# A change to a kernel

A Trainium2 kernel in Tile for eight cores. Each change is traced through the code before it is run; then its result is given, and at the end why.

## The inputs

From the reference program:

~~~python
D_MODEL = 2048
BATCH = 1
SEQ = 256
DEPTH = 1
GRID_W = 64
NA_HEADS = 8
NA_HEAD_DIM = 128
NA_WIDTH = NA_HEADS * NA_HEAD_DIM
NA_MAX_ROWS = 8
NA_COLS = 16
S5_GROUP = 16
S5_GROUPS = 64
S5_WIDTH = S5_GROUP * S5_GROUPS
S5_STATE = 64
D_FF = 256 * (-(-8 * D_MODEL // (3 * 256)))
IN_COLS = 3 * NA_WIDTH + S5_WIDTH + 2 * D_MODEL
LN_EPS = 1e-5
DEEPNORM_ALPHA = (2.0 * DEPTH) ** 0.25
DEEPNORM_BETA = (8.0 * DEPTH) ** -0.25
kernel_name = "hybrid_natten_s5_gated_deepnorm"
_drawn_inputs = setup_float32
def setup_float32(seed: int = 0) -> dict:
    key = jax.random.key(0)
    ks = jax.random.split(key, 32)
    f32 = jnp.float32
    L = DEPTH
    nrm = lambda k, shape, sc: jax.random.normal(k, shape, f32) * sc
    n = jnp.arange(S5_STATE, dtype=f32)
    return {
        "x": nrm(ks[0], (BATCH, SEQ, D_MODEL), 1.0),
        "w_in": nrm(ks[1], (L, D_MODEL, IN_COLS), D_MODEL ** -0.5),
        "b_gate": nrm(ks[2], (L, 2 * D_MODEL), 0.02),
        "na_rpb": nrm(ks[3], (L, NA_HEADS, 2 * NA_MAX_ROWS - 1, 2 * NA_COLS - 1), 0.1),
        "w_na_out": nrm(ks[4], (L, NA_WIDTH, D_MODEL), NA_WIDTH ** -0.5),
        "s5_a_re": -0.5 + nrm(ks[5], (L, 2, S5_GROUPS, S5_STATE), 0.01),
        "s5_a_im": math.pi * n + nrm(ks[6], (L, 2, S5_GROUPS, S5_STATE), 0.01),
        "s5_log_dt": jax.random.uniform(ks[7], (L, 2, S5_GROUPS), f32, math.log(1e-3), math.log(1e-1)),
        "s5_b_re": nrm(ks[8], (L, 2, S5_GROUPS, S5_STATE, S5_GROUP), (2 * S5_GROUP) ** -0.5),
        "s5_b_im": nrm(ks[9], (L, 2, S5_GROUPS, S5_STATE, S5_GROUP), (2 * S5_GROUP) ** -0.5),
        "s5_c_re": nrm(ks[10], (L, 2, S5_GROUPS, S5_GROUP, S5_STATE), (2 * S5_STATE) ** -0.5),
        "s5_c_im": nrm(ks[11], (L, 2, S5_GROUPS, S5_GROUP, S5_STATE), (2 * S5_STATE) ** -0.5),
        "s5_d": nrm(ks[12], (L, S5_GROUPS, S5_GROUP), 1.0),
        "w_glu": nrm(ks[13], (L, S5_WIDTH, S5_WIDTH), S5_WIDTH ** -0.5),
        "b_glu": nrm(ks[14], (L, S5_WIDTH), 0.02),
        "w_s5_out": nrm(ks[15], (L, S5_WIDTH, D_MODEL), S5_WIDTH ** -0.5),
        "w_out": nrm(ks[16], (L, D_MODEL, D_MODEL), DEEPNORM_BETA * D_MODEL ** -0.5),
        "ln1_g": 1.0 + nrm(ks[17], (L, D_MODEL), 0.02),
        "ln1_b": nrm(ks[18], (L, D_MODEL), 0.02),
        "w_ffn_gate": nrm(ks[19], (L, D_MODEL, D_FF), D_MODEL ** -0.5),
        "w_ffn_up": nrm(ks[20], (L, D_MODEL, D_FF), D_MODEL ** -0.5),
        "w_ffn_down": nrm(ks[21], (L, D_FF, D_MODEL), DEEPNORM_BETA * D_FF ** -0.5),
        "ln2_g": 1.0 + nrm(ks[22], (L, D_MODEL), 0.02),
        "ln2_b": nrm(ks[23], (L, D_MODEL), 0.02),
    }
def setup_float32(seed=0):
    import zlib
    import numpy as np
    out = dict(_drawn_inputs(seed))
    spreads = {}
    factors = {'b_gate': 52.792,
     'na_rpb': 8.0,
     's5_a_re': 64.0,
     's5_a_im': 60.592,
     's5_log_dt': 62.0,
     's5_b_re': 64.0,
     's5_b_im': 64.0,
     's5_c_re': 64.0,
     's5_c_im': 64.0,
     'b_glu': 56.612,
     'ln1_g': 2.712,
     'ln1_b': 2.726,
     'ln2_g': 8.015,
     'ln2_b': 8.153}
    for name, (base, spread) in spreads.items():
        noise = np.random.default_rng([zlib.crc32(name.encode()), seed]).standard_normal(out[name].shape)
        drawn = base * np.exp(spread * noise) if base else spread * noise
        out[name] = __import__('jax').numpy.asarray(drawn.astype(out[name].dtype))
    for name, factor in factors.items():
        out[name] = (out[name] * factor).astype(out[name].dtype)
    return out
def setup_inputs():
    return {k: jnp.asarray(v).astype(jnp.bfloat16) for k, v in setup_float32(0).items()}
~~~

## The kernel

This version passes the check below. Parts that the changes do not touch are left out, as marked.

~~~python
import math
import concourse.bass as bass
import concourse.tile as tile
from concourse import mybir
ALL = ("core_a", "core_b", "hbm")
BF = mybir.dt.bfloat16
F32 = mybir.dt.float32
I32 = mybir.dt.int32
AF = mybir.ActivationFunctionType
OP = mybir.AluOpType
ALPHA = 2.0 ** 0.25
EPS = 1e-5
PI = math.pi
MAGIC = 12582912.0
TWO_PI_HI = 6.28125
TWO_PI_LO = 2.0 * math.pi - 6.28125
def input_shard_spec():
    return {
        "na_rpb": (None, ALL, None, None),
        "w_na_out": (None, None, ALL),
        "s5_a_re": (None, None, ALL, None),
        "s5_a_im": (None, None, ALL, None),
# ... lines 23 to 36 left out
def kernel(tc, ins, outs):
    nc = tc.nc
    out = outs[0]
    V, S, G, T, Y = nc.vector, nc.scalar, nc.gpsimd, nc.tensor, nc.sync
# ... lines 41 to 43 left out
    with tc.sbuf_pool(name="base", bufs=1) as pb, tc.psum_pool(name="ps", bufs=8) as pp:
        def bank(shape, dt=F32):
            return pp.tile(shape, dt, name="bk", tag="bk")
        attA = pb.tile([128, 8, 256], BF, name="attA")
        ysA = pb.tile([128, 8, 256], BF, name="ysA")
        ys2A = pb.tile([128, 8, 256], BF, name="ys2A")
        mixA = [pb.tile([128, 8, 256], BF, name=f"mixA{i}") for i in range(2)]
        hA = [pb.tile([128, 8, 258], BF, name=f"hA{i}") for i in range(2)]
        stA = pb.tile([8, 512], F32, name="stA")
        shared = [attA, ysA, ys2A, *mixA, *hA, stA]
        state = {}
        def open_cc(tiles):
            mgr = tc.collective(replica_groups=[list(range(8))], shared_outs=[t[:] for t in tiles], sems=len(tiles))
            cc = mgr.__enter__()
            state.update(mgr=mgr, cc=cc, sems=list(cc.sems))
        def close_cc():
            state["mgr"].__exit__(None, None, None)
        def send(dst_tile, dst, src, pattern, **kw):
            sem = state["sems"].pop(0)
            inc = state["cc"].remote_dma_broadcast_einops(dst, src, remote_sem=sem, repeat=pattern, **kw)
            state["cc"].wait_inc(sem, inc, acquire=[dst_tile[:]])
        def gate(dmas, on):
            for d in dmas:
                tc.add_manual_dep(d.ins, on.ins.name, mybir.DependencyInfo(mybir.DependencyClass.Sync, mybir.DependencyReason.DATA),
                                  reason="weights queue behind the exchange")
        open_cc(shared)
        if True:
            wna = pb.tile([128, 8, 256], BF, name="wna")
            wglu = pb.tile([128, 8, 128], BF, name="wglu")
            wso = pb.tile([128, 8, 256], BF, name="wso")
            wout = pb.tile([128, 16, 256], BF, name="wout")
            wgu = pb.tile([128, 16, 1408], BF, name="wgu")
            ident = pb.tile([128, 128], BF, name="ident")
            rev = pb.tile([128, 128], BF, name="rev")
            ones = pb.tile([128, 128], BF, name="ones")
            onesf = pb.tile([8, 128], F32, name="onesf")
            epst = pb.tile([128, 1], F32, name="epst")
            xown = pb.tile([128, 2, 256], F32, name="xown")
            GA = pb.tile([128, 2, 256], BF, name="GA")
            GS = pb.tile([128, 2, 256], BF, name="GS")
            vt = pb.tile([128, 128], F32, name="vt")
            bgl = pb.tile([128, 5], F32, name="bgl")
# ... lines 86 to 90 left out
            ma = pb.tile([128, 2, 256], BF, name="ma")
            mix = [pb.tile([128, 256], BF, name=f"mix{i}") for i in range(2)]
            with tc.manual_schedule(engines={mybir.EngineType.PE, mybir.EngineType.DVE, mybir.EngineType.Activation, mybir.EngineType.Pool}), tc.sbuf_pool(name="early", bufs=1) as pe:
                wrm = pe.tile([128, 1], F32, name="wrm")
                V.memset(epst[:], EPS)
                S.activation(wrm[:], epst[:], AF.Exp)
                xtok = [pe.tile([128, 2048], BF, name=f"xtok{i}", tag=f"xt{i}") for i in range(2)]
                wu = pe.tile([128, 16, 128], BF, name="wu")
                wq = pe.tile([128, 16, 128], BF, name="wq")
                wk = pe.tile([128, 16, 128], BF, name="wk")
                wv = pe.tile([128, 16, 128], BF, name="wv")
                wga = pe.tile([128, 16, 256], BF, name="wga")
                wgs = pe.tile([128, 16, 256], BF, name="wgs")
                w_in = ins["w_in"]
                def ldw(t, c0, n, k0=0, k1=16):
                    return Y.dma_start(out=t[:, k0:k1], in_=w_in[0, k0 * 128:k1 * 128, bass.ds(pid_sp * n + c0, n)].rearrange("(k p) c -> p k c", p=128))
                arow = pe.tile([128, 128], BF, name="arow")
                V.memset(arow[:], 0.0)
                vrow = pe.tile([128, 128], BF, name="vrow")
                V.memset(vrow[:], 0.0)
                brow = pe.tile([128, 128], BF, name="brow")
                V.memset(brow[:], 0.0)
                wz = pe.tile([128, 512], BF, name="wz")
                V.memset(wz[:], 0.0)
                ldt = pe.tile([128, 8], BF, name="ldt")
                braw = [pe.tile([128, 8, 16], BF, name=f"braw{i}") for i in range(2)]
                crow = [pe.tile([128, 2, 64], BF, name=f"crow{i}") for i in range(2)]
                dcol = pe.tile([128, 1], BF, name="dcol")
                rb = pe.tile([128, 6, 64], BF, name="rb")
# ... lines 120 to 124 left out
                def ldb(E, i, d):
                    E.dma_start(out=braw[i][64 * d:64 * d + 64], in_=ins[("s5_b_re", "s5_b_im")[i]][0, d].rearrange("g s c -> s g c"))
# ... lines 127 to 132 left out
                S.dma_start(out=crow[0][:], in_=ins["s5_c_re"][0].rearrange("d g c s -> (g c) d s"))
                S.dma_start(out=crow[1][:], in_=ins["s5_c_im"][0].rearrange("d g c s -> (g c) d s"))
                ldw(wu, 3072, 128, 0, 8)
                ldw(wu, 3072, 128, 8, 16)
                ldw(wga, 4096, 256, 0, 8)
                ldw(wga, 4096, 256, 8, 16)
                ldw(wq, 0, 128)
                Y.dma_start(out=brow[0:2], in_=ins["b_gate"][0, bass.ds(pid_sp * 256, 256)].rearrange("(k p) -> k p", p=128))
                Y.dma_start(out=brow[2:4], in_=ins["b_gate"][0, bass.ds(pid_sp * 256 + 2048, 256)].rearrange("(k p) -> k p", p=128))
                Y.dma_start(out=brow[4:5], in_=ins["b_glu"][0:1, :])
                rpb = ins["na_rpb"]
                for rr in range(2):
                    base = (5 - rr) * 31 - 48
                    src = bass.AP(rpb[:].tensor, rpb[:].offset + base, [[1, 64], [31, 6], [1, 64]])
                    Y.dma_start(out=rb[64 * rr:64 * rr + 64], in_=src)
                ldw(wk, 1024, 128)
                ldw(wv, 2048, 128)
                Y.dma_start(out=wglu[:], in_=ins["w_glu"][0].rearrange("(k p) c -> p k c", p=128))
                ldw(wgs, 6144, 256, 0, 8)
                ldw(wgs, 6144, 256, 8, 16)
                Y.dma_start(out=wna[:], in_=ins["w_na_out"][0].rearrange("(k p) c -> p k c", p=128))
                Y.dma_start(out=vrow[0:16], in_=ins["ln1_g"][0].rearrange("(k p) -> k p", p=128))
                Y.dma_start(out=vrow[16:32], in_=ins["ln1_b"][0].rearrange("(k p) -> k p", p=128))
                Y.dma_start(out=vrow[32:34], in_=ins["ln1_g"][0, bass.ds(pid_sp * 256, 256)].rearrange("(k p) -> k p", p=128))
                Y.dma_start(out=vrow[34:36], in_=ins["ln1_b"][0, bass.ds(pid_sp * 256, 256)].rearrange("(k p) -> k p", p=128))
                after_ys = [Y.dma_start(out=wso[:], in_=ins["w_s5_out"][0].rearrange("(k p) c -> p k c", p=128)),
                            Y.dma_start(out=wout[:], in_=ins["w_out"][0].rearrange("(k p) c -> p k c", p=128))]
                wg_in, wu_in = ins["w_ffn_gate"][0], ins["w_ffn_up"][0]
                def ldff(w, c0, c1, o, k0=0, k1=16):
                    return Y.dma_start(out=wgu[:, k0:k1, o + c0:o + c1], in_=w[:, c0:c1].rearrange("(k p) c -> p k c", p=128)[:, k0:k1])
# ... lines 163 to 165 left out
                def warm(n, cols=512):
                    w = bank([128, 512])
                    for _ in range(n):
                        T.matmul(w[:, 0:cols], lhsT=wz[:, 0:128], rhs=wz[:, 0:cols], start=True, stop=True)
                exi = pe.tile([128, 59], I32, name="exi")
                ex = pe.tile([128, 59], F32, name="ex")
                lo, hi = slice(0, 64), slice(64, 128)
                G.iota(exi[lo, 0:8], pattern=[[-1, 8]], base=7, channel_multiplier=0)
                G.iota(exi[hi, 0:8], pattern=[[1, 8]], base=0, channel_multiplier=0)
                G.iota(exi[lo, 8:18], pattern=[[1, 10]], base=0, channel_multiplier=0)
                G.iota(exi[hi, 8:18], pattern=[[-1, 10]], base=9, channel_multiplier=0)
                G.iota(exi[lo, 19:27], pattern=[[-1, 8]], base=-1, channel_multiplier=0)
                G.iota(exi[hi, 19:27], pattern=[[1, 8]], base=-8, channel_multiplier=0)
                G.iota(exi[:, 27:59], pattern=[[8, 32]], base=0, channel_multiplier=0)
# ... lines 180 to 182 left out
                nident = pe.tile([128, 128], BF, name="nident")
                G.tensor_scalar(nident[:], ident[:], -1.0, 0.0, OP.mult, OP.add)
                r8m = pe.tile([128, 2, 8, 34], F32, name="r8m")
                G.memset(r8m[:], 0.0)
                Er = pe.tile([128, 2, 8, 34], BF, name="Er")
                Z = pe.tile([128, 2, 8, 34], BF, name="Z")
# ... lines 189 to 194 left out
                am = pe.tile([128, 2, 8], F32, name="am")
                V.tensor_copy(am[:], aps[:, 0:64].rearrange("p (a b) -> p a b", a=2)[:, :, 0:8])
                den = pe.tile([128, 8], F32, name="den")
                d2 = pe.tile([128, 2, 8], F32, name="d2")
                inv = pe.tile([128, 2, 8], F32, name="inv")
                G.tensor_tensor(d2[:], am[:], am[:], OP.mult)
                G.tensor_tensor(den[:], d2[:, 0], d2[:, 1], OP.add)
                bx = pe.tile([128, 2, 8, 16, 8], BF, name="bx", tag="bx")
                G.tensor_copy(bx[:, 0], braw[0][:].unsqueeze(3).to_broadcast([128, 8, 16, 8]))
                G.tensor_copy(bx[:, 1], braw[1][:].unsqueeze(3).to_broadcast([128, 8, 16, 8]))
                dt = pe.tile([128, 8], F32, name="dt")
                S.activation(dt[:], ldt[:], AF.Exp)
                lt = pe.tile([128, 2, 8], F32, name="lt")
                V.tensor_tensor(lt[:, 0], am[:, 0], dt[:], OP.mult)
                V.scalar_tensor_tensor(lt[:, 1], am[:, 1], 1.0 / (2 * PI), dt[:], OP.mult, OP.mult)
                mag = pe.tile([128, 8, 19], F32, name="mag")
# ... lines 211 to 213 left out
                r8 = pe.tile([128, 8], F32, name="r8")
                S.activation(r8[:], lt[:, 0], AF.Exp, scale=8.0)
                SC = 2 * PI * (1 - 1e-6)
                def turns(n, e0, name):
                    a = pe.tile([128, 8, n], F32, name="a" + name)
                    r = pe.tile([128, 8, n], F32, name="r" + name)
                    V.tensor_tensor(a[:], lt[:, 1].unsqueeze(2).to_broadcast([128, 8, n]),
                                    ex[:, e0:e0 + n].unsqueeze(1).to_broadcast([128, 8, n]), OP.mult)
                    V.tensor_scalar(r[:], a[:], MAGIC, -MAGIC, OP.add, OP.add)
                    V.tensor_tensor(a[:], a[:], r[:], OP.subtract)
                    return a, r
                aA, rA = turns(19, 8, "A")
                aB, rB = turns(32, 27, "B")
                xT = pe.tile([128, 16, 256], BF, name="xT")
                def xtr(tt, kh, ev):
                    xps = bank([128, 8, 128], BF)
                    for k in range(8):
                        T.transpose(xps[:, k], xtok[tt][:, kh * 1024 + k * 128:kh * 1024 + (k + 1) * 128], ident[:])
                    ev(xT[:, kh * 8:kh * 8 + 8, tt * 128:(tt + 1) * 128], xps[:])
                snA = pe.tile([128, 8, 19], F32, name="snA")
                rc = pe.tile([128, 8, 32], BF, name="rc")
                rs = pe.tile([128, 2, 8, 32], BF, name="rs")
                lp = pe.tile([128, 2, 8, 8], BF, name="lp")
                lam = pe.tile([128, 2, 8, 11], F32, name="lam")
                pr = [pe.tile([128, 2, 8, 128], BF, name=f"pr{i}") for i in range(2)]
                def prod(i, j, E=V):
                    E.tensor_tensor(pr[i][:, j].rearrange("p g (c t) -> p g c t", t=8), bx[:, j],
                                    lp[:, i].unsqueeze(2).to_broadcast([128, 8, 16, 8]), OP.mult)
# ... lines 242 to 250 left out
                prod(0, 0)
                xtr(1, 0, S.copy)
                prod(1, 1)
                xtr(1, 1, S.copy)
                prod(1, 0)
                V.reciprocal(den[:], den[:])
# ... lines 257 to 261 left out
                cst = pe.tile([128, 2, 8, 16], BF, name="cst")
                for i in range(2):
                    cps = bank([128, 128], BF)
                    T.transpose(cps[:], crow[i][:].rearrange("p d s -> p (d s)"), ident[:])
                    S.activation(cst[:, i], cps[:].rearrange("p (g c) -> p g c", g=8), AF.Copy, scale=1.0 if i == 0 else -1.0)
                cx = [pe.tile([128, 8, 16, 10], BF, name=f"cx{i}", tag=f"xt{i}") for i in range(2)]
                S.activation(rB[:], aB[:], AF.Sin, scale=0.5 * SC)
                G.tensor_copy(cx[1][:], cst[:, 1].unsqueeze(3).to_broadcast([128, 8, 16, 10]))
                G.tensor_copy(cx[0][:], cst[:, 0].unsqueeze(3).to_broadcast([128, 8, 16, 10]))
                fq = pe.tile([128, 2, 2, 8], F32, name="fq")
                F = pe.tile([128, 2, 8], F32, name="F")
# ... lines 273 to 276 left out
                lm = pe.tile([128, 2, 2, 8, 10], F32, name="lm")
                lc = pe.tile([128, 3, 8, 10], BF, name="lc")
                for i in range(2):
                    V.tensor_tensor(lm[:, i], lam[:, :, :, 0:10], F[:, i].unsqueeze(1).unsqueeze(3).to_broadcast([128, 2, 8, 10]), OP.mult)
                def proj(w, cols=slice(0, 128)):
                    ps = bank([128, 256])
                    for k in range(16):
                        T.matmul(ps[:], lhsT=w[:, k, cols], rhs=xT[:, k], start=(k == 0), stop=(k == 15))
                    return ps
                def proj_half(ps, w, cols, h):
                    for k in range(8 * h, 8 * h + 8):
                        T.matmul(ps[:], lhsT=w[:, k, cols], rhs=xT[:, k], start=(k == 0), stop=(k == 15))
                def gtanh(gps, dst, bcol, ft):
                    S.activation(dst[:, ft], gps[:], AF.Tanh, bias=bgl[:, bcol + ft:bcol + ft + 1], scale=0.5)
                def gproj(w, dst, bcol, ft):
                    gtanh(proj(w, slice(ft * 128, ft * 128 + 128)), dst, bcol, ft)
                Pt = pe.tile([128, 2, 8, 128], BF, name="Pt")
                terms = (((0, 0, ident), (1, 1, nident)), ((1, 0, ident), (0, 1, ident)))
                def ptr(o, gh):
                    pps = bank([128, 4, 128])
                    for g4 in range(4):
                        for n, (i, j, idn) in enumerate(terms[o]):
                            T.matmul(pps[:, g4], lhsT=pr[i][:, j, gh * 4 + g4], rhs=idn[:], start=(n == 0), stop=(n == 1))
                    S.copy(Pt[:, o, gh * 4:gh * 4 + 4], pps[:])
                ups = proj(wu)
                uT = pe.tile([128, 256], BF, name="uT")
                S.copy(uT[:], ups[:])
                ptr(0, 0)
                S.activation(rs[:, 0], aB[:], AF.Sin, scale=SC)
                ptr(0, 1)
                ptr(1, 0)
                ptr(1, 1)
                S.activation(rB[:], rB[:], AF.Square)
                S.activation(rs[:, 1], aB[:], AF.Sin, scale=-SC)
                V.tensor_tensor(lc[:, 0], lm[:, 0, 0], lm[:, 1, 1], OP.subtract)
                V.tensor_tensor(lc[:, 1], lm[:, 0, 1], lm[:, 1, 0], OP.add)
                V.scalar_tensor_tensor(lc[:, 2], lm[:, 0, 1], -1.0, lm[:, 1, 0], OP.mult, OP.subtract)
                Vt = pe.tile([128, 2, 16, 8], BF, name="Vt")
                V.transpose(Vt[:].rearrange("p g c t -> p t (g c)"), uT[:].rearrange("p (j t) -> p t j", t=8))
                V.tensor_scalar(rc[:], rB[:], -2.0, 1.0, OP.mult, OP.add)
                def lcx(i):
                    return lc[:, i].unsqueeze(2).to_broadcast([128, 8, 16, 10])
                ct = [pe.tile([128, 8, 16, 10], BF, name=f"ct{i}", tag=("ct0", "ct1", "ct0", "bx")[i]) for i in range(4)]
                CL = [pe.tile([128, 8, 16, 10], BF, name=f"CL{i}") for i in range(2)]
# ... lines 321 to 325 left out
                bz = [[pe.tile([128, 8, 32], BF, name=f"bz{d}{i}") for i in range(2)] for d in range(2)]
# ... lines 327 to 337 left out
                qT = pe.tile([128, 256], BF, name="qT")
                kT = pe.tile([128, 256], BF, name="kT")
                vv = pe.tile([128, 2, 128], BF, name="vv")
                u2 = bank([128, 2, 4, 32], BF)
                for a in range(2):
                    T.transpose(u2[:, a].rearrange("p q k -> p (q k)"), Vt[:, a].rearrange("p c t -> p (c t)"), ident[:])
                aps_g = [bank([128, 256]) for _ in range(2)]
                proj_half(aps_g[0], wga, slice(0, 128), 0)
                U = pe.tile([128, 8, 32], BF, name="U")
                Ur = pe.tile([128, 8, 32], BF, name="Ur")
                S.copy(U[:].rearrange("p (q a) k -> p a q k", a=2), u2[:])
                S.copy(Ur[:].rearrange("p (q a) k -> p a q k", a=2)[:, :, :, ::-1], u2[:])
                Eps = bank([128, 2, 8, 32])
                for d, src in ((0, U), (1, Ur)):
                    h = (lo, hi)[d]
                    for i in range(2):
                        for g in range(8):
                            T.matmul(Eps[h, i, g], lhsT=Pt[:, i, g, h], rhs=src[:, g], start=True, stop=True)
                Eb = pe.tile([128, 2, 8, 32], BF, name="Eb")
                S.copy(Eb[:], Eps[:])
                proj_half(aps_g[1], wga, slice(128, 256), 0)
                proj_half(aps_g[0], wga, slice(0, 128), 1)
                proj_half(aps_g[1], wga, slice(128, 256), 1)
                bps = bank([128, 128], BF)
                T.transpose(bps[:], brow[:], ident[:])
                S.mul(bgl[:], bps[:, 0:5], 0.5)
                S.activation(wrm[:], epst[:], AF.Gelu_apprx_tanh)
                for ft in range(2):
                    gtanh(aps_g[ft], GA, 0, ft)
                qps = proj(wq)
                S.mul(qT[:], qps[:], 128.0 ** -0.5)
                for rr in range(2):
                    h = slice(64 * rr, 64 * rr + 64)
                    G.affine_select(rb[h, :, 0:48], rb[h, :, 0:48], pattern=[[0, 6], [1, 48]], compare_op=OP.is_ge,
                                    fill=-1e30, base=-55, channel_multiplier=1)
                    G.affine_select(rb[h, :, 16:64], rb[h, :, 16:64], pattern=[[0, 6], [-1, 48]], compare_op=OP.is_ge,
                                    fill=-1e30, base=70 - 16, channel_multiplier=-1)
                G.memset(rev[:], 0.0)
                for rr in range(2):
                    h = slice(64 * rr, 64 * rr + 64)
                    G.affine_select(rev[h, h], rev[h, h], pattern=[[1, 64]], compare_op=OP.not_equal,
                                    fill=1.0, base=-63, channel_multiplier=1)
                dmask = pe.tile([128, 32], BF, name="dmask")
                G.memset(dmask[:], 0.0)
                for q in range(4):
                    G.affine_select(dmask[:], dmask[:], pattern=[[-1, 32]], compare_op=OP.not_equal, fill=1.0, base=-32 * q, channel_multiplier=1)
                dcf = pe.tile([128, 1], F32, name="dcf")
                G.tensor_copy(dcf[:], dcol[:])
                sps0 = bank([128, 2, 15, 16])
                for q in range(4):
                    o = slice(32 * q, 32 * q + 32)
                    for a in range(2):
                        g = 2 * q + a
                        for (d, pos, w, e0, st, en) in ((0, 7, 8, 0, True, False), (1, 7, 1, 9, False, True), (1, 0, 7, 2, True, True)):
                            for i in range(2):
                                T.matmul(sps0[o, a, pos:pos + w], lhsT=bz[d][i][:, g], rhs=CL[i][:, g, :, e0:e0 + w].rearrange("p c t -> p t c"),
                                         start=(st and i == 0), stop=(en and i == 1))
                strip = pe.tile([128, 2, 15, 16], BF, name="strip")
                S.copy(strip[:], sps0[:])
                kps = proj(wk)
                S.copy(kT[:], kps[:])
                sps = bank([128, 2, 256])
                for qt in range(2):
                    T.matmul(sps[:, qt], lhsT=qT[:, qt * 128:(qt + 1) * 128], rhs=kT[:], start=True, stop=False)
                    e0 = (2, 0)[qt]
                    T.matmul(sps[:, qt], lhsT=rev[:], rhs=rb[:, e0:e0 + 4].rearrange("p e k -> p (e k)"), start=False, stop=True)
                m1 = pe.tile([128, 2, 8, 32], BF, name="m1", tag="m1")
                m2 = pe.tile([128, 2, 8, 32], BF, name="m2", tag="m2")
                rcb = rc[:].unsqueeze(1).to_broadcast([128, 2, 8, 32])
                V.tensor_tensor(m1[:], Eb[:], rcb, OP.mult)
                V.tensor_tensor(m2[:, 0], Eb[:, 1], rs[:, 0], OP.mult)
                V.tensor_tensor(m2[:, 1], Eb[:, 0], rs[:, 1], OP.mult)
                V.tensor_tensor(Er[:, :, :, 0:32], m1[:], m2[:], OP.add)
                fl = "p a b c -> p (a b c)"
                V.tensor_tensor_scan(Z[:].rearrange(fl)[:, 1:544], r8m[:].rearrange(fl)[:, 0:543], Er[:].rearrange(fl)[:, 0:543], 0.0, OP.mult, OP.add)
                mx = pe.tile([128, 2], F32, name="mx")
                n1 = pe.tile([128, 2, 8, 32], BF, name="n1", tag="m1")
                n2 = pe.tile([128, 2, 8, 32], BF, name="n2", tag="m2")
                SS = pe.tile([128, 2, 8, 32], BF, name="SS")
                V.tensor_tensor(n1[:], Z[:, :, :, 0:32], rcb, OP.mult)
                V.tensor_tensor(n2[:, 0], Z[:, 1, :, 0:32], rs[:, 1], OP.mult)
                V.tensor_tensor(n2[:, 1], Z[:, 0, :, 0:32], rs[:, 0], OP.mult)
                V.tensor_tensor(SS[lo], n1[lo], n2[lo], OP.add)
                V.tensor_tensor(SS[hi][:, :, :, ::-1], n1[hi], n2[hi], OP.add)
                V.scalar_tensor_tensor(strip[:, :, 7], dmask[:].rearrange("p (a c) -> p a c", a=2), dcf[:], sps0[:, :, 7], OP.mult, OP.add)
                yps = bank([128, 2, 128])
                for t in range(8):
                    for q in range(4):
                        o = slice(32 * q, 32 * q + 32)
                        T.matmul(yps[o], lhsT=uT[o, t::8], rhs=strip[o, :, 7 - t:15 - t].rearrange("p a t c -> p a (t c)"),
                                 start=(t == 0), stop=False)
                for i in range(2):
                    for q in range(4):
                        for a in range(2):
                            g = 2 * q + a
                            T.matmul(yps[32 * q:32 * q + 32, a], lhsT=SS[:, i, g], rhs=CL[i][:, g, :, 1:9].rearrange("p c t -> p t c"),
                                     start=False, stop=(i == 1 and a == 1))
                vps = bank([128, 128], BF)
                T.transpose(vps[:], vrow[:], ident[:])
                V.tensor_reduce(mx[:], sps[:], axis=mybir.AxisListType.X, op=OP.max, negate=True)
                Yg = pe.tile([128, 8, 32], BF, name="Yg")
                S.activation(Yg[:].rearrange("p t (a c) -> p a t c", a=2), yps[:].rearrange("p a (t c) -> p a t c", t=8), AF.Gelu_apprx_tanh)
                Yt = pe.tile([128, 32, 8], BF, name="Yt")
                ytr = V.transpose(Yt[:].rearrange("p j t -> p t j"), Yg[:].rearrange("p t c -> p (t c)"))
                send(ysA, ysA[:], Yt[:].rearrange("p j t -> p (j t)"), "R p f -> S p R f")
                gate(after_ys, ytr)
                pex = pe.tile([128, 2, 256], BF, name="pex")
                sm = pe.tile([128, 2], F32, name="sm")
                for qt in range(2):
                    S.activation(pex[:, qt], sps[:, qt], AF.Exp, bias=mx[:, qt:qt + 1], accum_out=sm[:, qt:qt + 1])
                V.reciprocal(sm[:], sm[:])
                dg = pe.tile([128, 2, 128], BF, name="dg")
                for qt in range(2):
                    G.tensor_scalar(dg[:, qt], ident[:], sm[:, qt:qt + 1], 0.0, OP.mult, OP.add)
                for tt in range(2):
                    vps2 = bank([128, 128])
                    for k in range(16):
                        T.matmul(vps2[:], lhsT=xT[:, k, tt * 128:(tt + 1) * 128], rhs=wv[:, k], start=(k == 0), stop=(k == 15))
                    S.copy(vv[:, tt], vps2[:])
                S.copy(vt[:], vps[:])
                ptp = bank([128, 2, 256])
                for kt in range(2):
                    for qt in range(2):
                        T.matmul(ptp[:, kt, qt * 128:(qt + 1) * 128], lhsT=pex[:, qt, kt * 128:(kt + 1) * 128], rhs=dg[:, qt], start=True, stop=True)
                pT = pe.tile([128, 2, 256], BF, name="pT")
                S.copy(pT[:], ptp[:])
                aps2 = bank([128, 256])
                for kt in range(2):
                    T.matmul(aps2[:], lhsT=vv[:, kt], rhs=pT[:, kt], start=(kt == 0), stop=(kt == 1))
                atT = pe.tile([128, 256], BF, name="atT")
                V.tensor_copy(atT[:], aps2[:])
                send(attA, attA[:], atT[:], "R p f -> S p R f")
                zps = bank([128, 256])
                for k in range(8):
                    T.matmul(zps[:], lhsT=wglu[:, k], rhs=ysA[:, k], start=(k == 0), stop=(k == 7))
                zt = pe.tile([128, 256], BF, name="zt")
                S.activation(zt[:], zps[:], AF.Tanh, bias=bgl[:, 4:5], scale=0.5)
                ys2 = pe.tile([128, 256], BF, name="ys2")
                ys2i = V.scalar_tensor_tensor(ys2[:], zt[:], 1.0, ysA[:, bass.ds(pid_v, 1)].rearrange("p a f -> p (a f)"), OP.add, OP.mult)
                send(ys2A, ys2A[:], ys2[:], "R p f -> S p R f")
                gate(after_ys2, ys2i)
                for ft in range(2):
                    G.tensor_copy(hA[ft][:, :, 256:258], vt[:, ft:32:2].rearrange("p (v k) -> p k v", v=2))
                V.tensor_scalar(xown[:], xT[:, bass.ds(pid_v * 2, 2), :], ALPHA, None, OP.mult)
                def naout(ft):
                    ps = bank([128, 256])
                    for k in range(8):
                        T.matmul(ps[:], lhsT=wna[:, k, ft * 128:(ft + 1) * 128], rhs=attA[:, k], start=(k == 0), stop=(k == 7))
                    V.scalar_tensor_tensor(ma[:, ft], GA[:, ft], 1.0, ps[:], OP.add, OP.mult)
                gproj(wgs, GS, 2, 0)
                gproj(wgs, GS, 2, 1)
                naout(0)
                mt = pe.tile([128, 2, 256], BF, name="mt", tag="ct0")
                sops = [bank([128, 256]) for _ in range(2)]
                def s5out(ft):
                    for k in range(8):
                        T.matmul(sops[ft][:], lhsT=wso[:, k, ft * 128:(ft + 1) * 128], rhs=ys2A[:, k], start=(k == 0), stop=(k == 7))
                def mixf(ft):
                    V.scalar_tensor_tensor(mt[:, ft], GS[:, ft], 1.0, sops[ft][:], OP.add, OP.mult)
                    mi = V.scalar_tensor_tensor(mix[ft][:], mt[:, ft], 0.5, ma[:, ft], OP.mult, OP.add)
                    send(mixA[ft], mixA[ft][:], mix[ft][:], "R p f -> S p R f")
                    return mi
                s5out(0)
                mixf(0)
                naout(1)
                s5out(1)
                mi = mixf(1)
            with tc.manual_schedule(engines={mybir.EngineType.PE}), tc.sbuf_pool(name="late", bufs=1, reuse_waits="tile") as pl:
                wz2 = pl.tile([128, 512], BF, name="wz2")
                G.memset(wz2[:], 0.0)
                def warm(n):
                    w = bank([128, 512])
                    for _ in range(n):
                        T.matmul(w[:], lhsT=wz2[:, 0:128], rhs=wz2[:], start=True, stop=True)
                after_act = []
                wdn = [pl.tile([128, 8, 256], BF, name=f"wdn{i}") for i in range(5)]
                wdh = pl.tile([128, 8, 256], BF, name="wdh")
                wdv = ins["w_ffn_down"][0].rearrange("(r j) c -> j r c", r=8)
                after_h.append(Y.dma_start(out=wdh[64:128], in_=wdv[0:64]))
                for i in range(5):
                    (after_h if i < 3 else after_act).append(Y.dma_start(out=wdn[i][:], in_=wdv[64 + i * 128:192 + i * 128]))
                g2 = pl.tile([128, 256], BF, name="g2")
                b2 = pl.tile([128, 256], BF, name="b2")
# ... lines 521 to 523 left out
                h32 = pl.tile([128, 2, 256], F32, name="h32")
                hb = pl.tile([128, 2, 2, 256], BF, name="hb")
                hg = [pl.tile([128, 256], BF, name=f"hg{i}") for i in range(2)]
# ... lines 527 to 542 left out
                strow = pl.tile([1, 512], F32, name="strow")
# ... lines 544 to 546 left out
                actA = [pl.tile([128, 8, 256], BF, name=f"actA{i}") for i in range(5)]
                actH = pl.tile([128, 8, 256], BF, name="actH")
                fsA = [pl.tile([128, 8, 2], F32, name=f"fsA{i}") for i in range(2)]
                finA = [pl.tile([128, 8, 256], BF, name=f"finA{i}") for i in range(2)]
                close_cc()
                open_cc([*actA, actH, *fsA, *finA])
                def tile_lhs(j, r, ph):
                    return wgu[:, 2 * r + ph, j * 128:(j + 1) * 128]
                def mm_half(ps, j, ph):
                    for r in range(8):
                        T.matmul(ps[:], lhsT=tile_lhs(j, r, ph), rhs=hA[ph][:, r], start=(ph == 0 and r == 0), stop=(ph == 1 and r == 7))
                sgt = pl.tile([128, 6, 256], BF, name="sgt")
                def affine(ps):
                    a = pl.tile([128, 256], F32, name="af", tag="af", bufs=3)
                    wg = pl.tile([128, 2], F32, name="wg", tag="wg", bufs=3)
                    V.tensor_copy(wg[:], ps[:, 256:258])
                    V.tensor_tensor(a[:], ps[:, 0:256], rstd[:], OP.mult)
                    V.scalar_tensor_tensor(a[:], nmr[:], wg[:, 0:1], a[:], OP.mult, OP.add)
                    return a, wg
                def silu(a, wg, j):
                    S.activation(sgt[64:128, j], a[0:64], AF.Silu, bias=wg[0:64, 1:2])
                    if j < 5:
                        S.activation(sgt[0:64, j + 1], a[64:128], AF.Silu, bias=wg[64:128, 1:2])
                def up_act(a, wg, slot, p0, p1, dst):
                    return V.scalar_tensor_tensor(dst, a[p0:p1], wg[p0:p1, 1:2], sgt[p0:p1, slot], OP.add, OP.mult)
# ... lines 572 to 577 left out
                nmu = pl.tile([128, 256], F32, name="nmu")
                var = pl.tile([128, 256], F32, name="var")
                msq = pl.tile([128, 256], F32, name="msq")
                rstd = pl.tile([128, 256], F32, name="rstd")
                nmr = pl.tile([128, 256], F32, name="nmr")
# ... lines 583 to 592 left out
                for j in range(2, 11):
# ... lines 594 to 599 left out
                    elif j == 5:
                        silu(a, wg, 5)
                        ah = pl.tile([128, 256], BF, name="ah")
# ... lines 603 to 605 left out
                    else:
                        i = j - 6
                        aa = pl.tile([128, 256], BF, name="aa", tag="aa", bufs=5)
# ... lines 609 to 612 left out
                sqw = pl.tile([128, 1], F32, name="sqw")
                S.activation(sqw[:], sgt[:, 5, 0:1], AF.Sqrt, scale=0.0)
                ha = pl.tile([128, 2, 256], BF, name="ha")
                ht = pl.tile([128, 2, 256], F32, name="ht")
# ... lines 617 to 622 left out
                def down(n, tt, start, stop):
                    gath, w = pend[n]
                    for r in range(8):
                        T.matmul(dps[tt][:], lhsT=gath[:, r, tt * 128:(tt + 1) * 128], rhs=w[:, r],
                                 start=(start and r == 0), stop=(stop and r == 7))
# ... lines 628 to 638 left out
                for tt in range(2):
                    fs = pl.tile([128, 2], F32, name=f"fst{tt}")
                    f = pl.tile([128, 256], F32, name=f"ff{tt}")
                    sq = pl.tile([128, 256], BF, name="sq", tag="sq", bufs=2)
# ... lines 643 to 648 left out
                for tt in range(2):
                    f = ff[tt]
                    tot = pl.tile([128, 2], F32, name=f"tot{tt}")
                    V.tensor_reduce(tot[:], fsA[tt][:].rearrange("p r s -> p s r"), axis=mybir.AxisListType.X, op=OP.add)
                    mu2 = pl.tile([128, 1], F32, name=f"mu2{tt}")
                    v2 = pl.tile([128, 1], F32, name=f"v2{tt}")
# ... lines 655 to 660 left out
                    fin = pl.tile([128, 256], BF, name=f"fin{tt}")
# ... lines 662 to 668 left out
~~~

## The check

Each version is built for the chip and then run in the instruction-level simulator with its race detector on. The run must end, and the outputs must be finite and agree with the reference within bounds. A version can fail by a data race, a semaphore race, a deadlock, NaN or inf, wrong values, a read of memory that it has not written, or a refusal by the build. The simulator fills memory that was never written with NaN and refuses most reads of bytes that still belong to an earlier tile. Tile gives a tile its slot at its first write; tiles of one tag take their slots in the order in which the code first writes them, while other ready work may be reordered; a deadlock over slots is found when the kernel is built.

## Change 1, to the kernel above

~~~diff
--- before.py
+++ after.py
@@ -150,12 +150,12 @@
                 Y.dma_start(out=wglu[:], in_=ins["w_glu"][0].rearrange("(k p) c -> p k c", p=128))
                 ldw(wgs, 6144, 256, 0, 8)
                 ldw(wgs, 6144, 256, 8, 16)
-                Y.dma_start(out=wna[:], in_=ins["w_na_out"][0].rearrange("(k p) c -> p k c", p=128))
                 Y.dma_start(out=vrow[0:16], in_=ins["ln1_g"][0].rearrange("(k p) -> k p", p=128))
                 Y.dma_start(out=vrow[16:32], in_=ins["ln1_b"][0].rearrange("(k p) -> k p", p=128))
                 Y.dma_start(out=vrow[32:34], in_=ins["ln1_g"][0, bass.ds(pid_sp * 256, 256)].rearrange("(k p) -> k p", p=128))
                 Y.dma_start(out=vrow[34:36], in_=ins["ln1_b"][0, bass.ds(pid_sp * 256, 256)].rearrange("(k p) -> k p", p=128))
-                after_ys = [Y.dma_start(out=wso[:], in_=ins["w_s5_out"][0].rearrange("(k p) c -> p k c", p=128)),
+                after_ys = [Y.dma_start(out=wna[:], in_=ins["w_na_out"][0].rearrange("(k p) c -> p k c", p=128)),
+                            Y.dma_start(out=wso[:], in_=ins["w_s5_out"][0].rearrange("(k p) c -> p k c", p=128)),
                             Y.dma_start(out=wout[:], in_=ins["w_out"][0].rearrange("(k p) c -> p k c", p=128))]
                 wg_in, wu_in = ins["w_ffn_gate"][0], ins["w_ffn_up"][0]
                 def ldff(w, c0, c1, o, k0=0, k1=16):
@@ -266,6 +266,9 @@
                     S.activation(cst[:, i], cps[:].rearrange("p (g c) -> p g c", g=8), AF.Copy, scale=1.0 if i == 0 else -1.0)
                 cx = [pe.tile([128, 8, 16, 10], BF, name=f"cx{i}", tag=f"xt{i}") for i in range(2)]
                 S.activation(rB[:], aB[:], AF.Sin, scale=0.5 * SC)
+                S.activation(rB[:], rB[:], AF.Square)
+                S.activation(rs[:, 0], aB[:], AF.Sin, scale=SC)
+                S.activation(rs[:, 1], aB[:], AF.Sin, scale=-SC)
                 G.tensor_copy(cx[1][:], cst[:, 1].unsqueeze(3).to_broadcast([128, 8, 16, 10]))
                 G.tensor_copy(cx[0][:], cst[:, 0].unsqueeze(3).to_broadcast([128, 8, 16, 10]))
                 fq = pe.tile([128, 2, 2, 8], F32, name="fq")
@@ -302,12 +305,9 @@
                 uT = pe.tile([128, 256], BF, name="uT")
                 S.copy(uT[:], ups[:])
                 ptr(0, 0)
-                S.activation(rs[:, 0], aB[:], AF.Sin, scale=SC)
                 ptr(0, 1)
                 ptr(1, 0)
                 ptr(1, 1)
-                S.activation(rB[:], rB[:], AF.Square)
-                S.activation(rs[:, 1], aB[:], AF.Sin, scale=-SC)
                 V.tensor_tensor(lc[:, 0], lm[:, 0, 0], lm[:, 1, 1], OP.subtract)
                 V.tensor_tensor(lc[:, 1], lm[:, 0, 1], lm[:, 1, 0], OP.add)
                 V.scalar_tensor_tensor(lc[:, 2], lm[:, 0, 1], -1.0, lm[:, 1, 0], OP.mult, OP.subtract)
@@ -355,17 +355,19 @@
                             T.matmul(Eps[h, i, g], lhsT=Pt[:, i, g, h], rhs=src[:, g], start=True, stop=True)
                 Eb = pe.tile([128, 2, 8, 32], BF, name="Eb")
                 S.copy(Eb[:], Eps[:])
-                proj_half(aps_g[1], wga, slice(128, 256), 0)
-                proj_half(aps_g[0], wga, slice(0, 128), 1)
-                proj_half(aps_g[1], wga, slice(128, 256), 1)
+                S.activation(wrm[:], epst[:], AF.Gelu_apprx_tanh)
                 bps = bank([128, 128], BF)
                 T.transpose(bps[:], brow[:], ident[:])
                 S.mul(bgl[:], bps[:, 0:5], 0.5)
-                S.activation(wrm[:], epst[:], AF.Gelu_apprx_tanh)
-                for ft in range(2):
-                    gtanh(aps_g[ft], GA, 0, ft)
-                qps = proj(wq)
-                S.mul(qT[:], qps[:], 128.0 ** -0.5)
+                proj_half(aps_g[1], wga, slice(128, 256), 0)
+                proj_half(aps_g[0], wga, slice(0, 128), 1)
+                gtanh(aps_g[0], GA, 0, 0)
+                dmask = pe.tile([128, 32], BF, name="dmask")
+                G.memset(dmask[:], 0.0)
+                for q in range(4):
+                    G.affine_select(dmask[:], dmask[:], pattern=[[-1, 32]], compare_op=OP.not_equal, fill=1.0, base=-32 * q, channel_multiplier=1)
+                dcf = pe.tile([128, 1], F32, name="dcf")
+                G.tensor_copy(dcf[:], dcol[:])
                 for rr in range(2):
                     h = slice(64 * rr, 64 * rr + 64)
                     G.affine_select(rb[h, :, 0:48], rb[h, :, 0:48], pattern=[[0, 6], [1, 48]], compare_op=OP.is_ge,
@@ -377,12 +379,6 @@
                     h = slice(64 * rr, 64 * rr + 64)
                     G.affine_select(rev[h, h], rev[h, h], pattern=[[1, 64]], compare_op=OP.not_equal,
                                     fill=1.0, base=-63, channel_multiplier=1)
-                dmask = pe.tile([128, 32], BF, name="dmask")
-                G.memset(dmask[:], 0.0)
-                for q in range(4):
-                    G.affine_select(dmask[:], dmask[:], pattern=[[-1, 32]], compare_op=OP.not_equal, fill=1.0, base=-32 * q, channel_multiplier=1)
-                dcf = pe.tile([128, 1], F32, name="dcf")
-                G.tensor_copy(dcf[:], dcol[:])
                 sps0 = bank([128, 2, 15, 16])
                 for q in range(4):
                     o = slice(32 * q, 32 * q + 32)
@@ -394,13 +390,8 @@
                                          start=(st and i == 0), stop=(en and i == 1))
                 strip = pe.tile([128, 2, 15, 16], BF, name="strip")
                 S.copy(strip[:], sps0[:])
-                kps = proj(wk)
-                S.copy(kT[:], kps[:])
-                sps = bank([128, 2, 256])
-                for qt in range(2):
-                    T.matmul(sps[:, qt], lhsT=qT[:, qt * 128:(qt + 1) * 128], rhs=kT[:], start=True, stop=False)
-                    e0 = (2, 0)[qt]
-                    T.matmul(sps[:, qt], lhsT=rev[:], rhs=rb[:, e0:e0 + 4].rearrange("p e k -> p (e k)"), start=False, stop=True)
+                qps = proj(wq)
+                S.mul(qT[:], qps[:], 128.0 ** -0.5)
                 m1 = pe.tile([128, 2, 8, 32], BF, name="m1", tag="m1")
                 m2 = pe.tile([128, 2, 8, 32], BF, name="m2", tag="m2")
                 rcb = rc[:].unsqueeze(1).to_broadcast([128, 2, 8, 32])
@@ -432,15 +423,22 @@
                             g = 2 * q + a
                             T.matmul(yps[32 * q:32 * q + 32, a], lhsT=SS[:, i, g], rhs=CL[i][:, g, :, 1:9].rearrange("p c t -> p t c"),
                                      start=False, stop=(i == 1 and a == 1))
-                vps = bank([128, 128], BF)
-                T.transpose(vps[:], vrow[:], ident[:])
-                V.tensor_reduce(mx[:], sps[:], axis=mybir.AxisListType.X, op=OP.max, negate=True)
                 Yg = pe.tile([128, 8, 32], BF, name="Yg")
                 S.activation(Yg[:].rearrange("p t (a c) -> p a t c", a=2), yps[:].rearrange("p a (t c) -> p a t c", t=8), AF.Gelu_apprx_tanh)
                 Yt = pe.tile([128, 32, 8], BF, name="Yt")
                 ytr = V.transpose(Yt[:].rearrange("p j t -> p t j"), Yg[:].rearrange("p t c -> p (t c)"))
                 send(ysA, ysA[:], Yt[:].rearrange("p j t -> p (j t)"), "R p f -> S p R f")
                 gate(after_ys, ytr)
+                proj_half(aps_g[1], wga, slice(128, 256), 1)
+                gtanh(aps_g[1], GA, 0, 1)
+                kps = proj(wk)
+                S.copy(kT[:], kps[:])
+                sps = bank([128, 2, 256])
+                for qt in range(2):
+                    T.matmul(sps[:, qt], lhsT=qT[:, qt * 128:(qt + 1) * 128], rhs=kT[:], start=True, stop=False)
+                    e0 = (2, 0)[qt]
+                    T.matmul(sps[:, qt], lhsT=rev[:], rhs=rb[:, e0:e0 + 4].rearrange("p e k -> p (e k)"), start=False, stop=True)
+                V.tensor_reduce(mx[:], sps[:], axis=mybir.AxisListType.X, op=OP.max, negate=True)
                 pex = pe.tile([128, 2, 256], BF, name="pex")
                 sm = pe.tile([128, 2], F32, name="sm")
                 for qt in range(2):
@@ -454,19 +452,6 @@
                     for k in range(16):
                         T.matmul(vps2[:], lhsT=xT[:, k, tt * 128:(tt + 1) * 128], rhs=wv[:, k], start=(k == 0), stop=(k == 15))
                     S.copy(vv[:, tt], vps2[:])
-                S.copy(vt[:], vps[:])
-                ptp = bank([128, 2, 256])
-                for kt in range(2):
-                    for qt in range(2):
-                        T.matmul(ptp[:, kt, qt * 128:(qt + 1) * 128], lhsT=pex[:, qt, kt * 128:(kt + 1) * 128], rhs=dg[:, qt], start=True, stop=True)
-                pT = pe.tile([128, 2, 256], BF, name="pT")
-                S.copy(pT[:], ptp[:])
-                aps2 = bank([128, 256])
-                for kt in range(2):
-                    T.matmul(aps2[:], lhsT=vv[:, kt], rhs=pT[:, kt], start=(kt == 0), stop=(kt == 1))
-                atT = pe.tile([128, 256], BF, name="atT")
-                V.tensor_copy(atT[:], aps2[:])
-                send(attA, attA[:], atT[:], "R p f -> S p R f")
                 zps = bank([128, 256])
                 for k in range(8):
                     T.matmul(zps[:], lhsT=wglu[:, k], rhs=ysA[:, k], start=(k == 0), stop=(k == 7))
@@ -476,6 +461,26 @@
                 ys2i = V.scalar_tensor_tensor(ys2[:], zt[:], 1.0, ysA[:, bass.ds(pid_v, 1)].rearrange("p a f -> p (a f)"), OP.add, OP.mult)
                 send(ys2A, ys2A[:], ys2[:], "R p f -> S p R f")
                 gate(after_ys2, ys2i)
+                ptp = bank([128, 2, 256])
+                for kt in range(2):
+                    for qt in range(2):
+                        T.matmul(ptp[:, kt, qt * 128:(qt + 1) * 128], lhsT=pex[:, qt, kt * 128:(kt + 1) * 128], rhs=dg[:, qt], start=True, stop=True)
+                pT = pe.tile([128, 2, 256], BF, name="pT")
+                S.copy(pT[:], ptp[:])
+                gs0 = bank([128, 256])
+                proj_half(gs0, wgs, slice(0, 128), 0)
+                aps2 = bank([128, 256])
+                for kt in range(2):
+                    T.matmul(aps2[:], lhsT=vv[:, kt], rhs=pT[:, kt], start=(kt == 0), stop=(kt == 1))
+                atT = pe.tile([128, 256], BF, name="atT")
+                V.tensor_copy(atT[:], aps2[:])
+                send(attA, attA[:], atT[:], "R p f -> S p R f")
+                proj_half(gs0, wgs, slice(0, 128), 1)
+                gtanh(gs0, GS, 2, 0)
+                gproj(wgs, GS, 2, 1)
+                vps = bank([128, 128], BF)
+                T.transpose(vps[:], vrow[:], ident[:])
+                S.copy(vt[:], vps[:])
                 for ft in range(2):
                     G.tensor_copy(hA[ft][:, :, 256:258], vt[:, ft:32:2].rearrange("p (v k) -> p k v", v=2))
                 V.tensor_scalar(xown[:], xT[:, bass.ds(pid_v * 2, 2), :], ALPHA, None, OP.mult)
@@ -484,9 +489,6 @@
                     for k in range(8):
                         T.matmul(ps[:], lhsT=wna[:, k, ft * 128:(ft + 1) * 128], rhs=attA[:, k], start=(k == 0), stop=(k == 7))
                     V.scalar_tensor_tensor(ma[:, ft], GA[:, ft], 1.0, ps[:], OP.add, OP.mult)
-                gproj(wgs, GS, 2, 0)
-                gproj(wgs, GS, 2, 1)
-                naout(0)
                 mt = pe.tile([128, 2, 256], BF, name="mt", tag="ct0")
                 sops = [bank([128, 256]) for _ in range(2)]
                 def s5out(ft):
@@ -498,9 +500,10 @@
                     send(mixA[ft], mixA[ft][:], mix[ft][:], "R p f -> S p R f")
                     return mi
                 s5out(0)
+                naout(0)
                 mixf(0)
+                s5out(1)
                 naout(1)
-                s5out(1)
                 mi = mixf(1)
             with tc.manual_schedule(engines={mybir.EngineType.PE}), tc.sbuf_pool(name="late", bufs=1, reuse_waits="tile") as pl:
                 wz2 = pl.tile([128, 512], BF, name="wz2")
~~~

### Trace

1. Hunks in order.
 - h1: the `wna` load moves from the plain `Y` list to the head of `after_ys`, so `gate` now covers it.
 - h2/h3: `Square` on `rB` and the two `Sin` writes of `rs` move up on ScalarE.
 - h4: the Gelu dummy on `wrm`, then `bps`/`bgl`, come before `aps_g[1]` half 0 and `aps_g[0]` half 1; only `GA[:,0]` is finished there; `dmask`/`dcf` move up on Pool.
 - h5: removes the old `dmask` place.
 - h6: `proj(wq)` follows `strip`; `kps` and `sps` leave.
 - h7: `vps` leaves; after the `ysA` send come `aps_g[1]` half 1, `GA[:,1]`, `kps`, `sps` and the `mx` reduce.
 - h8/h9: the `attA` chain follows the `ys2A` send; `gs0` is new and splits the first `wgs` projection; `vps`/`vt` move there.
 - h10/h11: `naout(0)` follows `s5out(0)`, and `s5out(1)` precedes `naout(1)`.

2. h1: can the gated `wna` load close a cycle? `gate(after_ys, ytr)` makes it wait for `ytr`, the transpose of `Yg`. `Yg` comes from `yps`, which needs `uT`, `strip`, `SS`, `CL`; none reads `wna`, nor anything listed on `Y` behind it (`wso`, `wout`, `ldff`). The `vrow` loads precede it and feed only `vps`. The first reader is `naout(0)`, `lhsT=wna[:, k, ft*128:...]`, later than `ytr`; the same tile carries the DMA-to-matmul dependency. The bytes have one writer before one reader. No cycle.

3. h2: who writes what the moved ScalarE lines read? `aB` is finished by `turns(32, 27, "B")`, whose last line subtracts into `a`. `rB` gets `Sin` at 0.5·SC on the line just above, then `Square` in place. The reader is `V.tensor_scalar(rc[:], rB[:], -2.0, 1.0, ...)`, giving 1−2sin², still later. `rs[:,0]` is sin(+) and `rs[:,1]` sin(−), read only in the printed `m2`/`n2` lines. The values match the old place as far as printed lines show; lines 273 to 276 are left out, so a write of `aB` there cannot be checked.

4. h4: is `bgl` written before each use as bias? `T.transpose(bps[:], brow[:], ident[:])`, `S.mul(bgl[:], bps[:, 0:5], 0.5)`, then `gtanh(aps_g[0], GA, 0, 0)` reads column 0. Later reads: column 1 (`GA` ft 1), 4 (`zt`), 2 and 3 (`GS`). All five columns come from `brow[0:5]`. ScalarE gets `Eb` copy, `wrm`, `bgl`, tanh; none of these waits for something later on ScalarE. `bps` itself needs only `brow` and `ident`.

5. Are the split accumulations intact? `aps_g[0]`: half 0 runs k=0..7 with start at k=0; half 1 runs k=8..15 with stop at 15. `aps_g[1]`: half 0 after `bps`, then `sps0`, `qps`, `yps`, then half 1. The Trainium skill's PSUM page says `first_mm` clears bits over one 2 KiB bank by the quadrants written; every intervening `start=True` goes to another bank tile, and pool tiles are padded to one bank. `aps_g[1]` keeps its slot until `gtanh(aps_g[1], GA, 0, 1)`. Likewise `gs0`: k=0..7, then `aps2` in another bank, then k=8..15, then `gtanh(gs0, GS, 2, 0)`. Sums hold, 16 terms each.

6. Can the eight banks deadlock, with PE order fixed? First writes after `u2`: `aps_g[0]`, `Eps`, `bps`, `aps_g[1]`, `sps0`, `qps`, `yps`, `kps`, `sps`, `vps2`, `vps2`, `zps`, `ptp`, `gs0`, `aps2`, the `gproj` bank, `vps`, `sops[0]`, naout bank, `sops[1]`, naout bank.
 - At `yps`, the live tiles are at most `aps_g[1]`, `sps0`, `qps`, `yps`, plus any not yet evacuated.
 - Under the strictest view, a tile waits for the release of the eighth before it. `aps_g[1]` is followed by `sps0`(1), `qps`(2), `yps`(3), and is released by its tanh before `kps`(4) in program order. `sps` is followed by `vps2`, `vps2`, `zps`, `ptp`, `gs0`, `aps2`, `gproj`, `vps`(8); its readers, the reduce and both `Exp`, come before the first `vps2`.
 - `sps0` lives to the strip fix on VectorE; eighth after it is `ptp` (`qps` 1, `yps` 2, `kps` 3, `sps` 4, `vps2` 5 and 6, `zps` 7, `ptp` 8), and that fix precedes `yps`.
 - `gs0` is followed by only `aps2` before its tanh.
 No slot waits on a later releaser in the printed order.

7. h4 Pool moves: `dmask`, `dcf` write their own tiles, then the `rb` selects, then `rev`. `dcf` reads `dcol`; its load is not in the printed lines (120 to 132 are partly left out), but the copy existed before and Tile orders a DMA tile. `rev` and the masked `rb` are read in the `sps` matmuls, now later. `dmask`/`dcf` are read by the `strip[:, :, 7]` fix, later too. Pool touches no PSUM here.

8. h6/h7: `qT` is written from `qps` after `strip`, `kT` from `kps`, and both precede `sps`. For each qt the group is start, then stop, so `sps[:,0]` closes before `sps[:,1]` starts in the shared bank; the second `start` clears bits only, and the first sum is complete. `mx` is written by the reduce after that, then read as `Exp` bias. VectorE reduce behind `ytr` waits for PE, and PE's `sps` waits for `qT`, `kT`, `rev`, `rb`: no VectorE work later than the reduce.

9. h8/h9: do the exchanges still pair? `send` pops the semaphores in trace order: `ysA`, `ys2A`, `attA`, `mixA0`, `mixA1`, from a list of eight. Each send has its own semaphore, and all eight cores run the same program, so indices agree. `wait_inc(..., acquire=[dst_tile[:]])` names the right tile each time. Does any core need `attA` before `ys2A` leaves? `zps` reads `wglu` and `ysA`; `ys2` reads `zt` and `ysA`; neither touches `attA`. In the other direction, `ptp` waits for `pex`, `dg`, not for `ys2A`. PE blocked at `zps` waits for peers' `ysA`, which every core sends earlier. The weights gated on `ys2i` likewise depend on nothing in the attention tail.

10. `pex`, `sm`, `dg`, `vv` are produced before `zps` and consumed after; all are separate tiles. Of the ones sharing tags, `mt` on `ct0` and `n1`/`n2` on `m1`/`m2` keep their order: `mt` is first written in `mixf(0)`, long after the `ct` readers.

11. `vt` is written from `vps` before `G.tensor_copy(hA[ft][:, :, 256:258], vt[...])` and after the `vrow` loads, over a zeroed tile. `GS` halves 0 and 1 are written before `mixf`; `GA[:,1]` before `naout(1)`.

12. h10/h11: `naout(0)` writes `ma[:,0]`, then `mixf(0)` reads it with `sops[0]` complete; `naout(1)` writes `ma[:,1]`, then `mixf(1)`. PE order is `ys2A`, `attA`, `ys2A`, `attA` reads, all waits on sends already issued. `mi` remains `mixf(1)`.

13. Space and operands: the only new name is `gs0`, a [128,256] fp32 tile of 1 KiB per partition in one bank. No SBUF tile grows. Each moved instruction keeps its engine and operand types.

14. Weighing: nothing open is certain. The riskiest change is `aps_g[1]` held half-accumulated across `sps0`, `qps` and `yps`; its own bank slot, released only by `gtanh(aps_g[1], GA, 0, 1)` before `kps`, closes it. Residual risk lies in the left-out lines and the send queue. Forecast: the version should pass.

Verdict before the run: it passes the check (chance of passing: 89 in 100).

### Result

The version passed the check.

## Why change 1 passed

A near version read memory that it had not written, or went out of bounds:

~~~text
concourse.bass_interp.WorkerFailure: Worker process crashed during simulation: 1 (exit code 1), 2 (exit code 1), 3 (exit code 1), 4 (exit code 1), 5 (exit code 1), 6 (exit code 1), 7 (exit code 1), 8 (exit code 1)
Worker 1 raised RuntimeError: Attempt to read data for sbuf tensor vt_130 (id: 27) accessed memory that's uninitialized
(The other workers' errors are in this exception's `raised`, and on stderr.)
~~~

From that version to this one:

~~~diff
--- before.py
+++ after.py
@@ -462,6 +462,4 @@
                 send(ys2A, ys2A[:], ys2[:], "R p f -> S p R f")
                 gate(after_ys2, ys2i)
-                for ft in range(2):
-                    G.tensor_copy(hA[ft][:, :, 256:258], vt[:, ft:32:2].rearrange("p (v k) -> p k v", v=2))
                 ptp = bank([128, 2, 256])
                 for kt in range(2):
@@ -484,4 +482,6 @@
                 T.transpose(vps[:], vrow[:], ident[:])
                 S.copy(vt[:], vps[:])
+                for ft in range(2):
+                    G.tensor_copy(hA[ft][:, :, 256:258], vt[:, ft:32:2].rearrange("p (v k) -> p k v", v=2))
                 V.tensor_scalar(xown[:], xT[:, bass.ds(pid_v * 2, 2), :], ALPHA, None, OP.mult)
                 def naout(ft):
~~~

The change moves the producer of `vt` far down: `vps = bank([128, 128], BF)`, its transpose of `vrow` and `S.copy(vt[:], vps[:])` leave their early places and now stand after `gproj(wgs, GS, 2, 1)`. The place that could most easily break is the reader, `G.tensor_copy(hA[ft][:, :, 256:258], vt[:, ft:32:2]...)`, because in the old order it came directly after the `ys2A` send and its gate.

Tile derives dependencies from the accesses in the order in which the code makes them (from the language description). A read placed above the only write gets no edge from that write. The near version kept the two `hA` copies directly below `gate(after_ys2, ys2i)`, above the moved `S.copy(vt[:], vps[:])`. Its message, "sbuf tensor vt_130 ... accessed memory that's uninitialized", fits that: nothing had written `vt`. The message names the tensor and not the instruction; but the only thing that differs between the versions is the place of the `hA` copies, and this version passed, so they are the reader.

Here the loop over `ft` stands directly after `S.copy(vt[:], vps[:])`, so the copy on Pool waits for ScalarE. `vrow` is loaded, over a zero fill, well before the transpose. The other moves also keep each writer ahead of its readers in the printed lines.

The trace in hindsight. Step 11 decided it: `vt` "is written from `vps` before `G.tensor_copy(hA[ft]...`", which is the order the near version lacked. Step 14 named the half-accumulated `aps_g[1]` as the riskiest access instead; it was sound.

Step 10 is false on one name: `sm` among those "produced before `zps` and consumed after". `sm` is read by the `G.tensor_scalar(dg[:, qt], ...)` lines, which stand before `zps`; `pex`, `dg` and `vv` are read after it. Nothing turns on this.

The bank distances of step 6 recount correctly. Steps 3 and 7 admitted left-out lines (273 to 276, the `dcol` load); step 10's claim about the `ct` readers rested on left-out lines unmarked. The result settles these doubts for the simulator only; no run on a chip is shown.

To carry over. When a tile's producer is moved later in a Tile kernel, find every reader of that tile and check that each still stands below the write in the code, since a read traced above the write gets no dependency on it.
